# Start-up phase of the hybrid trunk: pre-norm weight broadcast, PE warm-up and the split of the first weight slab across engines

A Trainium2 kernel in raw Bass, reviewed for correctness before it was run.

## The reference

~~~python
import jax, jax.numpy as jnp
from jax import lax
import numpy as np
D_MODEL = 1024
BATCH = 1
SEQ = 512
DEPTH = 2
N_MIXERS = 2
SSD_EXPAND = 2
D_INNER = SSD_EXPAND * D_MODEL
HEAD_DIM = 64
N_SSD_HEADS = D_INNER // HEAD_DIM
N_SSD_GROUPS = 4
HEADS_PER_GROUP = N_SSD_HEADS // N_SSD_GROUPS
D_STATE = 128
SSD_CONV = 4
CHUNK = 128
D_XBC = D_INNER + 2 * N_SSD_GROUPS * D_STATE
D_IN_PROJ = D_INNER + D_XBC + N_SSD_HEADS
DT_MIN = 1e-3
DT_MAX = 1e-1
A_MIN = 1.0
A_MAX = 16.0
POOL_WINDOWS = (2, 4, 8, 16)
N_POOL_GROUPS = len(POOL_WINDOWS)
POOL_GROUP_DIM = D_MODEL // N_POOL_GROUPS
D_FF = 2816
FFN_CONV = 3
EPS = 1e-6
kernel_name = 'hybrid_ssd_pool_convffn_trunk'
def rms_norm(x, w):
    xf = x.astype(jnp.float32)
    xf = xf * lax.rsqrt(jnp.mean(xf * xf, axis=-1, keepdims=True) + EPS)
    return (xf * w.astype(jnp.float32)).astype(x.dtype)
def causal_depthwise_conv(x, w, b):
    k = w.shape[0]
    y = lax.conv_general_dilated(x, w[:, None, :].astype(x.dtype), window_strides=(1,),
                                 padding=[(k - 1, 0)],
                                 dimension_numbers=('NWC', 'WIO', 'NWC'),
                                 feature_group_count=x.shape[-1])
    return y + b.astype(x.dtype)
def segsum_decay(a_cum):
    q = a_cum.shape[-1]
    mask = jnp.tril(jnp.ones((q, q), dtype=bool))
    diff = a_cum[..., :, None] - a_cum[..., None, :]
    return jnp.exp(jnp.where(mask, diff, -jnp.inf))
def ssd_chunked(xh, dt, a, bm, cm):
    b, l, h, p = xh.shape
    g, n = bm.shape[2], bm.shape[3]
    r = h // g
    nc = l // CHUNK
    xf = xh.astype(jnp.float32).reshape(b, nc, CHUNK, g, r, p)
    dtc = dt.reshape(b, nc, CHUNK, g, r)
    bc = bm.astype(jnp.float32).reshape(b, nc, CHUNK, g, n)
    cc = cm.astype(jnp.float32).reshape(b, nc, CHUNK, g, n)
    a_dt = jnp.moveaxis(dtc * a.reshape(g, r), 2, -1)
    a_cum = jnp.cumsum(a_dt, axis=-1)
    xdt = xf * dtc[..., None]
    decay = segsum_decay(a_cum)
    cb = jnp.einsum('bclgn,bcsgn->bcgls', cc, bc)
    y_diag = jnp.einsum('bcgls,bcgrls,bcsgrp->bclgrp', cb, decay, xdt)
    decay_to_end = jnp.exp(a_cum[..., -1:] - a_cum)
    states = jnp.einsum('bcsgn,bcgrs,bcsgrp->bcgrpn', bc, decay_to_end, xdt)
    chunk_decay = jnp.exp(a_cum[..., -1])
    def step(carry, inp):
        st, dec = inp
        return carry * dec[..., None, None] + st, carry
    h0 = jnp.zeros((b, g, r, p, n), jnp.float32)
    _, prev = lax.scan(step, h0, (jnp.moveaxis(states, 1, 0), jnp.moveaxis(chunk_decay, 1, 0)))
    prev = jnp.moveaxis(prev, 0, 1)
    y_off = jnp.einsum('bclgn,bcgrpn,bcgrl->bclgrp', cc, prev, jnp.exp(a_cum))
    return (y_diag + y_off).reshape(b, l, h, p)
def ssd_mixer(u, w_in, conv_w, conv_b, dt_bias, a_log, d_skip, norm_w, w_out):
    b, l, _ = u.shape
    zxbcdt = u @ w_in.astype(u.dtype)
    z, xbc, dt = jnp.split(zxbcdt, [D_INNER, D_INNER + D_XBC], axis=-1)
    xbc = jax.nn.silu(causal_depthwise_conv(xbc, conv_w, conv_b))
    xs, bm, cm = jnp.split(xbc, [D_INNER, D_INNER + N_SSD_GROUPS * D_STATE], axis=-1)
    xh = xs.reshape(b, l, N_SSD_HEADS, HEAD_DIM)
    bm = bm.reshape(b, l, N_SSD_GROUPS, D_STATE)
    cm = cm.reshape(b, l, N_SSD_GROUPS, D_STATE)
    dt = jax.nn.softplus(dt.astype(jnp.float32) + dt_bias.astype(jnp.float32))
    a = -jnp.exp(a_log.astype(jnp.float32))
    y = ssd_chunked(xh, dt, a, bm, cm)
    y = y + d_skip.astype(jnp.float32)[:, None] * xh.astype(jnp.float32)
    y = y.reshape(b, l, D_INNER) * jax.nn.silu(z.astype(jnp.float32))
    yg = y.reshape(b, l, N_SSD_GROUPS, D_INNER // N_SSD_GROUPS)
    yg = yg * lax.rsqrt(jnp.mean(yg * yg, axis=-1, keepdims=True) + EPS)
    y = (yg.reshape(b, l, D_INNER) * norm_w.astype(jnp.float32)).astype(u.dtype)
    return y @ w_out.astype(u.dtype)
def pool_mixer(u, w_pool, scale):
    b, l, d = u.shape
    uf = u.astype(jnp.float32)
    cs = jnp.pad(jnp.cumsum(uf, axis=1), ((0, 0), (1, 0), (0, 0)))
    pos = jnp.arange(1, l + 1, dtype=jnp.float32)[None, :, None]
    groups = []
    for k, w in enumerate(POOL_WINDOWS):
        cg = cs[..., k * POOL_GROUP_DIM:(k + 1) * POOL_GROUP_DIM]
        lagged = jnp.pad(cg, ((0, 0), (w - 1, 0), (0, 0)))[:, :l]
        mean = (cg[:, 1:] - lagged) / jnp.minimum(pos, float(w))
        groups.append(mean - uf[..., k * POOL_GROUP_DIM:(k + 1) * POOL_GROUP_DIM])
    mixed = jnp.stack(groups, axis=2)
    out = jnp.einsum('blgc,gcd->blgd', mixed, w_pool.astype(jnp.float32)).reshape(b, l, d)
    return (out * scale.astype(jnp.float32)).astype(u.dtype)
def conv_ffn(u, w_up, conv_w, conv_b, w_down):
    h = u @ w_up.astype(u.dtype)
    h = causal_depthwise_conv(h, conv_w, conv_b)
    gate, val = jnp.split(h, 2, axis=-1)
    return (jax.nn.silu(gate) * val) @ w_down.astype(u.dtype)
def setup_inputs(seed: int = 0) -> dict:
    key = jax.random.key(seed)
    ks = jax.random.split(key, 24)
    n_ssd = (DEPTH + N_MIXERS - 1) // N_MIXERS
    n_pool = DEPTH // N_MIXERS
    nrm = jax.random.normal
    x = nrm(ks[0], (BATCH, SEQ, D_MODEL), jnp.float32)
    ssd_w_in = nrm(ks[1], (n_ssd, D_MODEL, D_IN_PROJ), jnp.float32) * D_MODEL ** -0.5
    ssd_conv_w = nrm(ks[2], (n_ssd, SSD_CONV, D_XBC), jnp.float32) * SSD_CONV ** -0.5
    ssd_conv_b = nrm(ks[3], (n_ssd, D_XBC), jnp.float32) * 0.01
    u = jax.random.uniform(ks[4], (n_ssd, N_SSD_HEADS), jnp.float32)
    dt0 = jnp.exp(u * (np.log(DT_MAX) - np.log(DT_MIN)) + np.log(DT_MIN))
    ssd_dt_bias = dt0 + jnp.log(-jnp.expm1(-dt0))
    ssd_a_log = jnp.log(jax.random.uniform(ks[5], (n_ssd, N_SSD_HEADS), jnp.float32, A_MIN, A_MAX))
    ssd_d = 1.0 + 0.1 * nrm(ks[6], (n_ssd, N_SSD_HEADS), jnp.float32)
    ssd_norm_w = 1.0 + 0.1 * nrm(ks[7], (n_ssd, D_INNER), jnp.float32)
    ssd_w_out = nrm(ks[8], (n_ssd, D_INNER, D_MODEL), jnp.float32) * D_INNER ** -0.5
    pool_w = nrm(ks[9], (n_pool, N_POOL_GROUPS, POOL_GROUP_DIM, POOL_GROUP_DIM), jnp.float32) * POOL_GROUP_DIM ** -0.5
    pool_scale = 1.0 + 0.1 * nrm(ks[10], (n_pool, D_MODEL), jnp.float32)
    ffn_w_up = nrm(ks[11], (DEPTH, D_MODEL, 2 * D_FF), jnp.float32) * D_MODEL ** -0.5
    ffn_conv_w = nrm(ks[12], (DEPTH, FFN_CONV, 2 * D_FF), jnp.float32) * FFN_CONV ** -0.5
    ffn_conv_b = nrm(ks[13], (DEPTH, 2 * D_FF), jnp.float32) * 0.01
    ffn_w_down = nrm(ks[14], (DEPTH, D_FF, D_MODEL), jnp.float32) * D_FF ** -0.5
    norm_mix_pre = 1.0 + 0.1 * nrm(ks[15], (DEPTH, D_MODEL), jnp.float32)
    norm_mix_post = 1.0 + 0.1 * nrm(ks[16], (DEPTH, D_MODEL), jnp.float32)
    norm_ffn_pre = 1.0 + 0.1 * nrm(ks[17], (DEPTH, D_MODEL), jnp.float32)
    norm_ffn_post = 1.0 + 0.1 * nrm(ks[18], (DEPTH, D_MODEL), jnp.float32)
    return {'x': x, 'ssd_w_in': ssd_w_in, 'ssd_conv_w': ssd_conv_w, 'ssd_conv_b': ssd_conv_b,
            'ssd_dt_bias': ssd_dt_bias, 'ssd_a_log': ssd_a_log, 'ssd_d': ssd_d,
            'ssd_norm_w': ssd_norm_w, 'ssd_w_out': ssd_w_out, 'pool_w': pool_w,
            'pool_scale': pool_scale, 'ffn_w_up': ffn_w_up, 'ffn_conv_w': ffn_conv_w,
            'ffn_conv_b': ffn_conv_b, 'ffn_w_down': ffn_w_down, 'norm_mix_pre': norm_mix_pre,
            'norm_mix_post': norm_mix_post, 'norm_ffn_pre': norm_ffn_pre,
            'norm_ffn_post': norm_ffn_post}
def reference(x, ssd_w_in, ssd_conv_w, ssd_conv_b, ssd_dt_bias, ssd_a_log, ssd_d,
              ssd_norm_w, ssd_w_out, pool_w, pool_scale, ffn_w_up, ffn_conv_w, ffn_conv_b,
              ffn_w_down, norm_mix_pre, norm_mix_post, norm_ffn_pre, norm_ffn_post):
    for i in range(DEPTH):
        j = i // N_MIXERS
        h = rms_norm(x, norm_mix_pre[i])
        if i % N_MIXERS == 0:
            mix = ssd_mixer(h, ssd_w_in[j], ssd_conv_w[j], ssd_conv_b[j], ssd_dt_bias[j],
                            ssd_a_log[j], ssd_d[j], ssd_norm_w[j], ssd_w_out[j])
        else:
            mix = pool_mixer(h, pool_w[j], pool_scale[j])
        x = x + rms_norm(mix, norm_mix_post[i])
        f = conv_ffn(rms_norm(x, norm_ffn_pre[i]), ffn_w_up[i], ffn_conv_w[i], ffn_conv_b[i],
                     ffn_w_down[i])
        x = x + rms_norm(f, norm_ffn_post[i])
    return x
_drawn_inputs = setup_inputs
def setup_inputs(seed=0):
    import zlib
    import numpy as np
    out = dict(_drawn_inputs(seed))
    spreads = {}
    factors = {'ssd_conv_b': 4.5, 'ffn_conv_b': 5.133}
    for name, (base, spread) in spreads.items():
        noise = np.random.default_rng([zlib.crc32(name.encode()), seed]).standard_normal(out[name].shape)
        drawn = base * np.exp(spread * noise) if base else spread * noise
        out[name] = __import__('jax').numpy.asarray(drawn.astype(out[name].dtype))
    for name, factor in factors.items():
        out[name] = (out[name] * factor).astype(out[name].dtype)
    return out
~~~

## The kernel before

This version passed the check below.

Parts that the change does not touch are left out, as marked.

~~~python
from contextlib import ExitStack
import concourse.bass as bass
from concourse import mybir
F32 = mybir.dt.float32
F32R = mybir.dt.float32r
ALU = mybir.AluOpType
ACT = mybir.ActivationFunctionType
P = 128
EPS = 1e-6
POOL_WINDOWS = (2, 4, 8, 16)
EDGE = 16
def hybrid_trunk(nc, x, ssd_w_in, ssd_conv_w, ssd_conv_b, ssd_dt_bias, ssd_a_log, ssd_d, ssd_norm_w,
                 ssd_w_out, pool_w, pool_scale, ffn_w_up, ffn_conv_w, ffn_conv_b, ffn_w_down,
                 norm_mix_pre, norm_mix_post, norm_ffn_pre, norm_ffn_post, out):
    T, D = x.shape[1:]
    DB = D // P
    NCH = T // P
    HALF = T // 2
    D_INNER = ssd_w_out.shape[1]
    IB = D_INNER // P
    HEADS = ssd_a_log.shape[1]
    G = 4
    HPG = HEADS // G
    HD = D_INNER // HEADS
    D_XBC = ssd_conv_w.shape[2]
    CB = D_XBC // P
    SSD_TAPS = ssd_conv_w.shape[1]
    D_FF = ffn_w_down.shape[1]
    FB = D_FF // P
    FFN_TAPS = ffn_conv_w.shape[1]
    QPG = IB // G
    OFF = [(0, 1), (0, 2), (0, 3), (1, 2), (1, 3), (2, 3)]
    assert (T, DB, NCH, IB, HPG, HD, CB, FB) == (512, 8, 4, 16, 8, 64, 24, 22)
    SLAB = 2 * D
    BC_SLABS = (CB - IB) // 2
    X_SLABS = IB // 2
    Z_SLABS = IB // 2
    OUT_SLABS = IB // 2
    UP_SLABS = FB
    DOWN_SLABS = FB // 2
    S_BC = 0
    S_X = S_BC + BC_SLABS
    S_Z = S_X + 1
    S_OUT = S_X + X_SLABS + Z_SLABS
    S_UP = [S_OUT + OUT_SLABS, 0]
    S_DOWN = [S_UP[0] + UP_SLABS, 0]
    S_POOL = S_DOWN[0] + DOWN_SLABS
# ... lines 48 to 57 left out
    ROWS = {}
# ... lines 59 to 63 left out
    PAR_ROWS = at
    PAR_TILES = (PAR_ROWS + P - 1) // P
# ... lines 66 to 79 left out
    with ExitStack() as ctx:
        def sb(name, shape, dt=F32, scope=ctx):
            return scope.enter_context(nc.sbuf_tensor(name, shape, dt))
        def sem(name):
            return ctx.enter_context(nc.semaphore(name))
        bank = ctx.enter_context(nc.psum_tensor("bank", [P, 8, T], F32))
        xres = sb("xres", [P, NCH, D])
        h_hi = sb("h_hi", [P, DB, T], F32R)
        h_lo = sb("h_lo", [P, DB, T], F32R)
        raw = [sb(f"raw{s}", [P, SLAB]) for s in range(2)]
        w_hi = [sb(f"w_hi{s}", [P, SLAB], F32R) for s in range(2)]
        w_lo = [sb(f"w_lo{s}", [P, SLAB], F32R) for s in range(2)]
        par = sb("par", [P, PAR_TILES * P])
        ident = sb("ident", [P, P])
        upper = sb("upper", [P, P])
        ones = sb("ones", [P, P])
        eps = sb("eps", [P, 32])
        tmp = sb("tmp", [P, 4, T])
        pre_b = sb("pre_b", [P, D])
        post_b = sb("post_b", [P, D])
        ss_f, rms_f, rr_f = (sb(n, [P, 4, NCH]) for n in ("ss_f", "rms_f", "rr_f"))
# ... lines 101 to 104 left out
        KB = 256
# ... lines 106 to 109 left out
        with ExitStack() as scope:
# ... lines 111 to 119 left out
            SM = [P, NCH, HEADS]
# ... lines 121 to 138 left out
        with ExitStack() as scope:
            sb("gap_w", [P, 8], scope=scope)
            wf_hi = [sb(f"wf_hi{s}", [P, SLAB], F32R, scope=scope) for s in range(2)]
            wf_lo = [sb(f"wf_lo{s}", [P, SLAB], F32R, scope=scope) for s in range(2)]
            sb("gap_f", [P, 16 * KB - 8], scope=scope)
            stage = sb("stage", [P, NCH, D], scope=scope)
            post2_b = sb("post2_b", [P, D], scope=scope)
            pre2_b = sb("pre2_b", [P, D], scope=scope)
            pool_scale_b = sb("pool_scale_b", [P, D], scope=scope)
        with ExitStack() as scope:
            sb("gap_dt", [P, 64 * KB], scope=scope)
            wdt_raw = sb("wdt_raw", [P, DB, HEADS], scope=scope)
            wdt_hi = sb("wdt_hi", [P, DB, HEADS], F32R, scope=scope)
            wdt_lo = sb("wdt_lo", [P, DB, HEADS], F32R, scope=scope)
        ac_dram = nc.dram_tensor("ac_dram", (HEADS, T), F32, kind="Internal").ap()
        slab_in = [sem("slab_in0"), sem("slab_in1")]
        part_in, part_hi, part_lo = sem("part_in"), sem("part_hi"), sem("part_lo")
        hi_ready, lo_ready = sem("hi_ready"), sem("lo_ready")
        pool_scaled = sem("pool_scaled")
        blk_done, dt_mm, z_done = sem("blk_done"), sem("dt_mm"), sem("z_done")
        rows_used, f_done = sem("rows_used"), sem("f_done")
        consts, consts_step, win_ready = sem("consts"), sem("consts_step"), sem("win_ready")
        params_in, heads_loaded = sem("params_in"), sem("heads_loaded")
        par_T, par_ready = sem("par_T"), sem("par_ready")
        x_in = [sem(f"x_in{c}") for c in range(NCH)]
        pre_in, post_in, second_in = sem("pre_in"), sem("post_in"), sem("second_in")
        f_sq, f_rms, f_rr, t_ready, x_new = sem("f_sq"), sem("f_rms"), sem("f_rr"), sem("t_ready"), sem("x_new")
        x_sq, x_rms, x_rr, xn_ready = sem("x_sq"), sem("x_rms"), sem("x_rr"), sem("xn_ready")
        pre_spread, pre_kept, xn_half = sem("pre_spread"), sem("pre_kept"), sem("xn_half")
        tr_done, h_hi_ready, h_ready = sem("tr_done"), sem("h_hi_ready"), sem("h_ready")
        out_stored = sem("out_stored")
        half_done, half_sq, half_part, half_scaled, half_out = (sem("half_done"), sem("half_sq"), sem("half_part"),
                                                                sem("half_scaled"), sem("half_out"))
        wdt_in, wdt_hi_ready, wdt_ready = sem("wdt_in"), sem("wdt_hi_ready"), sem("wdt_ready")
        dt_feat_ready, dt_T = sem("dt_feat_ready"), sem("dt_T")
        dt_vec, dt_act, cum_ready, end_ready = sem("dt_vec"), sem("dt_act"), sem("cum_ready"), sem("end_ready")
        ac_rows_mm, ac_rows_ready, ac_stored = sem("ac_rows_mm"), sem("ac_rows_ready"), sem("ac_stored")
        rows_in, fs_in = [sem("rows_in0"), sem("rows_in1")], [sem("fs_in0"), sem("fs_in1")]
        conv_tap, conv_part, conv_done, conv_silu = sem("conv_tap"), sem("conv_part"), sem("conv_done"), sem("conv_silu")
        cb_mm, diag_ready, off_ready = sem("cb_mm"), sem("diag_ready"), sem("off_ready")
        x_tok_mm, xdt_ready, xde_ready = sem("x_tok_mm"), sem("xdt_ready"), sem("xde_ready")
        diff_ready, relu_ready, exp_ready, m_ready = sem("diff_ready"), sem("relu_ready"), sem("exp_ready"), sem("m_ready")
        fs_ready, yo_mm, yd_mm, gate_ready = sem("fs_ready"), sem("yo_mm"), sem("yd_mm"), sem("gate_ready")
        y_step, y_done = sem("y_step"), sem("y_done")
        ysq_ready, ysq_added, sum_mm = sem("ysq_ready"), sem("ysq_added"), sem("sum_mm")
        grms_ready, gs_ready = sem("grms_ready"), sem("gs_ready")
        yn_ready, y_hi_ready, y_ready = sem("yn_ready"), sem("y_hi_ready"), sem("y_ready")
        gate_silu, u_ready, act_hi_ready, act_ready = sem("gate_silu"), sem("u_ready"), sem("act_hi_ready"), sem("act_ready")
        PRIMED = {
            "vector": [u_ready, act_ready],
        }
        def prime(eng, name):
            for s in PRIMED[name]:
                eng.sem_inc(s, 1)
        def col(name, i):
            c = ROWS[name] + i
            return par[:, c:c + 1] if isinstance(i, int) else par[:, bass.ds(c, 1)]
# ... lines 196 to 201 left out
        def chunked(ap, n=P):
            return ap.rearrange("p (c l) -> p c l", l=n)
        def cs(c):
            return slice(c * P, (c + 1) * P)
        ASIDE = {S_UP[0]: 0, S_UP[0] + 1: 1, S_POOL: 0, S_UP[1]: 1}
        def w_parts(n, i=0):
            if isinstance(i, int) and n + 2 * i in ASIDE:
                return wf_hi[ASIDE[n + 2 * i]], wf_lo[ASIDE[n + 2 * i]]
            return w_hi[n % 2], w_lo[n % 2]
        def load(sp, n, source, view, i=0):
            if n >= 2:
                sp.wait_ge(lo_ready, n - 1 + 2 * i)
            sp.dma_start(view(raw[n % 2]), source).then_inc(slab_in[n % 2], 16)
        def split_hi(act, n, i=0, freed=None):
            act.wait_ge(slab_in[n % 2], 16 * (n // 2 + 1) + 16 * i)
            if freed is not None:
                act.wait_ge(*freed)
            act.activation(w_parts(n, i)[0][:], raw[n % 2][:], ACT.Copy).then_inc(hi_ready, 1)
        def split_lo(dve, n, i=0):
            dve.wait_ge(hi_ready, n + 1 + 2 * i)
            hi, lo = w_parts(n, i)
            dve.tensor_tensor(lo[:], raw[n % 2][:], hi[:].bitcast(F32), ALU.subtract).then_inc(lo_ready, 1)
        FIRST_PART = slice(0, SLAB // 2)
        LAST_PART = slice(SLAB // 2, SLAB)
        def first_load(sp, source):
            rows = by_cols(raw[0])
            sp.dma_start(rows[:, 0:DB // 2, :], source[:, 0:DB // 2, :]).then_inc(part_in, 16)
            sp.dma_start(rows[:, DB // 2:, :], source[:, DB // 2:, :]).then_inc(slab_in[0], 16)
        def first_part_hi(act):
            act.wait_ge(part_in, 16)
            act.activation(w_hi[0][:, FIRST_PART], raw[0][:, FIRST_PART], ACT.Copy).then_inc(part_hi, 1)
        def last_part_hi(dve):
            dve.wait_ge(slab_in[0], 16)
            dve.tensor_copy(w_hi[0][:, LAST_PART], raw[0][:, LAST_PART]).then_inc(hi_ready, 1)
        def first_part_lo(dve):
            dve.wait_ge(part_hi, 1)
            dve.tensor_tensor(w_lo[0][:, FIRST_PART], raw[0][:, FIRST_PART], w_hi[0][:, FIRST_PART].bitcast(F32),
                              ALU.subtract).then_inc(part_lo, 1)
        def last_part_lo(dve):
            dve.wait_ge(hi_ready, 1)
            dve.wait_ge(part_lo, 1)
            dve.tensor_tensor(w_lo[0][:, LAST_PART], raw[0][:, LAST_PART], w_hi[0][:, LAST_PART].bitcast(F32),
                              ALU.subtract).then_inc(lo_ready, 1)
        def three_passes(pe, dst, wh, wl, xh, xl, first, last, **kw):
            pe.matmul(dst, wh, xh, start=first, stop=False, **kw)
            pe.matmul(dst, wh, xl, start=False, stop=False, **kw)
            return pe.matmul(dst, wl, xh, start=False, stop=last, **kw)
        def block_product(pe, dst, slot, j):
            wh, wl, c = by_cols(w_hi[slot]), by_cols(w_lo[slot]), slice(j * P, (j + 1) * P)
            for k in range(DB):
                mm = three_passes(pe, dst, wh[:, k, c], wl[:, k, c], h_hi[:, k, :], h_lo[:, k, :],
                                  k == 0, k == DB - 1)
            return mm
        def f_view(c):
            return bank[:, 2 * c:2 * c + 2, :].rearrange("p b n -> p (b n)")
        def f_stats_act(act, u, c):
            at = 4 * u + c + 1
            act.wait_ge(f_done, at)
            act.activation(stage[:, c, :], f_view(c), ACT.Square, accum_out=ss_f[:, u, c:c + 1]).then_inc(f_sq, 1)
            act.wait_ge(f_sq, at)
            act.activation(rms_f[:, u, c:c + 1], ss_f[:, u, c:c + 1], ACT.Sqrt, bias=eps[:, 0:1],
                           scale=1.0 / D).then_inc(f_rms, 1)
        LAST = NCH - 1
        HALVES = [slice(0, T), slice(T, 2 * T)]
        def last_stats_act(act):
            at = 4 * 4
            act.wait_ge(half_done, 1)
            act.activation(stage[:, LAST, HALVES[0]], bank[:, 2 * LAST, :], ACT.Square,
                           accum_out=ss_f[:, 3, LAST:LAST + 1]).then_inc(half_sq, 1)
# ... lines 271 to 329 left out
        PAR_BANK, IDLE_BANK, PRE_BANK = 3, 0, 2
        def feature_bank(v, c, j):
            return (4 + 2 * (c % 2) if v == 0 else 2 * c) + j
        def transposes_pe(pe, v, c):
            if (v, c) != (0, 0):
                pe.wait_ge(xn_ready, 4 * v + c + 1)
            if v == 0 and c >= 2:
                pe.wait_ge(h_ready, 2 * (c - 2) + 2)
            for j in range(2):
                if (v, c) == (0, 0):
                    pe.wait_ge(*((xn_half, 1) if j == 0 else (xn_ready, 1)))
                for q in range(4):
                    mm = pe.transpose(bank[:, feature_bank(v, c, j), cs(q)], stage[:, c, cs(4 * j + q)], ident[:])
                mm.then_inc(tr_done, 1)
        def features_act(act, v, c):
            for j in range(2):
                act.wait_ge(tr_done, 8 * v + 2 * c + j + 1)
                act.activation(h_hi[:, 4 * j:4 * j + 4, cs(c)], chunked(bank[:, feature_bank(v, c, j), :]),
                               ACT.Copy).then_inc(h_hi_ready, 1)
        def features_dve(dve, v, c):
            for j in range(2):
                dve.wait_ge(h_hi_ready, 8 * v + 2 * c + j + 1)
                dve.tensor_tensor(h_lo[:, 4 * j:4 * j + 4, cs(c)], chunked(bank[:, feature_bank(v, c, j), :]),
                                  h_hi[:, 4 * j:4 * j + 4, cs(c)].bitcast(F32), ALU.subtract).then_inc(h_ready, 1)
        def keep_busy_pe(pe, n):
            for _ in range(n):
                pe.transpose(bank[:, IDLE_BANK, 0:P], ident[:], ident[:])
        def spread_pre_pe(pe):
            pe.wait_ge(pre_in, 16)
            for j in range(2):
                pe.matmul(bank[:, PRE_BANK + j, :], ones[0:1, :], pre_b[0:1, j * T:(j + 1) * T], start=True,
                          stop=True).then_inc(pre_spread, 1)
        def pre_view():
            return bank[:, PRE_BANK:PRE_BANK + 2, :].rearrange("p b n -> p (b n)")
        def keep_pre_act(act):
            act.wait_ge(xn_ready, 2)
            act.activation(pre_b[:, :], pre_view(), ACT.Copy).then_inc(pre_kept, 1)
        def first_scale_dve(dve):
            dve.wait_ge(x_rms, 1)
            dve.reciprocal(rr_x[:, 0, 0:1], rms_x[:, 0, 0:1]).then_inc(x_rr, 1)
            dve.wait_ge(x_rr, 1)
            for j, done in enumerate((xn_half, xn_ready)):
                dve.wait_ge(pre_spread, j + 1)
                dve.scalar_tensor_tensor(stage[:, 0, j * T:(j + 1) * T], xres[:, 0, j * T:(j + 1) * T],
                                         rr_x[:, 0, 0:1], bank[:, PRE_BANK + j, :], ALU.mult,
                                         ALU.mult).then_inc(done, 1)
        def params_pe(pe):
            pe.wait_ge(params_in, 16 * len(par_pieces))
            pe.wait_ge(pre_kept, 1)
            for t in range(PAR_TILES):
                mm = pe.transpose(bank[:, PAR_BANK, cs(t)], par_rows[:, t, :], ident[:])
            mm.then_inc(par_T, 1)
        def first_slab_hi(pe, n, part):
            if n == 0 and part == 0:
                pe.wait_ge(part_hi, 1)
            elif n == 0 or part == 0:
                pe.wait_ge(hi_ready, n + 1)
        def first_slab_lo(pe, n, part):
            if n == 0 and part == 0:
                pe.wait_ge(part_lo, 1)
            elif n == 0 or part == 0:
                pe.wait_ge(lo_ready, n + 1)
# ... lines 392 to 431 left out
        BC_BANK = [0, 1, 2, 3, 4, 5, 6, 1]
# ... lines 433 to 460 left out
        DT_STEPS = 16
        def dt_feat_act(act):
            act.wait_ge(dt_mm, 1)
            act.activation(sq[0:HEADS, :], bank[0:HEADS, 7, :], ACT.Copy).then_inc(dt_feat_ready, 1)
        def dt_chain_act(act):
            act.wait_ge(heads_loaded, 48)
# ... lines 467 to 473 left out
        def ac_rows_act(act):
            act.wait_ge(ac_rows_mm, 1)
            act.activation(gate[0:HEADS, :], bank[0:HEADS, 7, :], ACT.Copy).then_inc(ac_rows_ready, 1)
        def dt_decays_act(act):
            act.wait_ge(cum_ready, 1)
            act.activation(a_cum[:], small(bank[:, 2, 0:NCH * HEADS]), ACT.Copy).then_inc(dt_act, 1)
            act.activation(chunk_decay[:], small(bank[:, 3, 0:NCH * HEADS]), ACT.Exp).then_inc(dt_act, 1)
            act.wait_ge(dt_vec, DT_STEPS)
# ... lines 482 to 525 left out
        def dt_split_act(act):
            act.wait_ge(wdt_in, 16)
            act.activation(wdt_hi[:], wdt_raw[:], ACT.Copy).then_inc(wdt_hi_ready, 1)
        def dt_split_dve(dve):
            dve.wait_ge(wdt_hi_ready, 1)
# ... lines 531 to 542 left out
        def dt_sums_pe(pe):
            pe.wait_ge(dt_vec, 13)
            for c in range(NCH):
                mm = pe.matmul(bank[0:HEADS, 7, cs(c)], a_dt[:, c, :], upper[:], start=True, stop=True)
            mm.then_inc(ac_rows_mm, 1)
            pe.wait_ge(conv_done, 4)
            rhs = a_dt[:].rearrange("p c h -> p (c h)")
            pe.matmul(bank[:, 2, 0:NCH * HEADS], upper[:], rhs, start=True, stop=True)
            pe.matmul(bank[:, 3, 0:NCH * HEADS], ones[:], rhs, start=True, stop=True).then_inc(cum_ready, 1)
        X_BANK, Z_BANK, TOK_BANK, YO_BANK, YD_BANK = 1, 4, 5, 6, 7
        CB_BANK = [0, 2, 3, 3]
        CB_AT = [0, 0, 0, 2 * P]
        SUM_BANK = [0, 0, 0, 2]
# ... lines 556 to 568 left out
        def cb_pe(pe, g):
# ... lines 570 to 579 left out
            for c in range(NCH):
                n = T - c * P
                mm = pe.matmul(bank[:, CB_BANK[c], CB_AT[c]:CB_AT[c] + n], xbc[:, IB + g, cs(c)],
                               xbc[:, IB + G + g, c * P:T], start=True, stop=True)
            mm.then_inc(cb_mm, 1)
        def off_act(act, g):
# ... lines 586 to 589 left out
            for j, (i, b, n) in enumerate(((0, 0, 3), (3, 2, 2), (5, 3, 1))):
                act.wait_ge(diag_ready, 3 * g + j + 1)
                act.activation(off[:, i:i + n, :], chunked(bank[:, b, P:P + n * P]), ACT.Copy).then_inc(off_ready, 1)
        def diag_dve(dve, g):
            dve.wait_ge(cb_mm, g + 1)
# ... lines 595 to 616 left out
        def sums_pe(pe, g):
# ... lines 618 to 628 left out
            for part in parts:
                mm = pe.matmul(bank[:, SUM_BANK[g], :], ones[:], part[:, :], start=part is parts[0],
                               stop=part is parts[-1])
            mm.then_inc(sum_mm, 1)
        def y_pe(pe, p):
# ... lines 634 to 648 left out
            for c in range(NCH):
                for h in range(2):
                    mm = pe.matmul(bank[h * HD:(h + 1) * HD, YD_BANK, cs(c)],
                                   xdt[:, c * P + h * HD:c * P + (h + 1) * HD], decay[:, p % 2, h, cs(c)],
                                   start=True, stop=True)
            mm.then_inc(yd_mm, 1)
        def scan_pe(pe, k):
# ... lines 656 to 688 left out
        def square_act(act, p):
# ... lines 690 to 694 left out
            else:
                if p > 1:
                    act.wait_ge(ysq_added, squares_added(p))
                act.activation(sq[:, :], xbc[:, p, :], ACT.Square).then_inc(ysq_ready, 1)
        def add_squares_pool(pool, p):
            pool.wait_ge(ysq_ready, p + 1)
            if squares_added(p):
                pool.wait_ge(ysq_added, squares_added(p))
            pool.tensor_tensor(sq_sum[:, :], sq_sum[:, :], sq[:, :], ALU.add).then_inc(ysq_added, 1)
        def rms_act(act, g):
            act.wait_ge(sum_mm, g + 1)
# ... lines 706 to 708 left out
        def y_hi_act(act, s):
# ... lines 710 to 712 left out
            else:
                act.wait_ge(cb_mm, G)
            act.activation(y_hi[s % 2][:, :, :], xbc[:, 2 * s:2 * s + 2, :], ACT.Copy).then_inc(y_hi_ready, 1)
        def scan_act(act, k):
            n = S_X + 2 + k
# ... lines 718 to 840 left out
        def first_rows(pe, n, xs, banks_read):
            for c in range(NCH):
                if c == 2:
                    pe.wait_ge(*banks_read)
                mm = rows_chunk(pe, n, xs, c, first=True)
            mm.then_inc(rows_used, 1)
        def next_rows(pe, n, xs):
# ... lines 848 to 859 left out
        def last_rows(pe, n, xs, ready, chunk0=None, chunk1=None, halved=False):
# ... lines 861 to 864 left out
            for c in range(2):
                rows_chunk(pe, n + 1, xs[1], c, last=True).then_inc(f_done, 1)
            rows_chunk(pe, n, xs[0], 2)
            rows_chunk(pe, n + 1, xs[1], 2, last=True).then_inc(f_done, 1)
            if chunk0 is not None:
                chunk0()
# ... lines 871 to 873 left out
            else:
                rows_chunk(pe, n + 1, xs[1], 3, last=True, between=chunk1).then_inc(f_done, 1)
        def out_xs(s):
            return [(y_hi[s % 2][:, k, :], y_lo[s % 2][:, k, :]) for k in range(2)]
# ... lines 878 to 928 left out
        def up_act(act, l, i):
# ... lines 930 to 948 left out
            for j in range(2):
                act.wait_ge(u_ready, 1 + FB * l + j + 1 + 2 * i)
                act.activation(act_hi[:, bass.ds(2 * i + j, 1), :].rearrange("p a l -> p (a l)"),
                               tmp[:, 2 + j, :], ACT.Copy).then_inc(act_hi_ready, 1)
        def up_dve(dve, l, i):
            for s in range(2):
# ... lines 955 to 973 left out
        def pool_mix_pe(pe, c):
# ... lines 975 to 977 left out
            for j in range(2):
                for q in range(4):
                    b, at = 4 * j + q, q * P
                    w = b // 2
                    if c == 0:
                        pe.matmul(bank[:, j, at:at + EDGE], stage[:, 0, cs(b)], win_first[:, w, :],
                                  start=True, stop=True)
                        mm = pe.matmul(bank[:, j, at + EDGE:at + P], stage[:, 0, cs(b)], win_main[:, w, EDGE:],
                                       start=True, stop=True)
                    else:
                        pe.matmul(bank[:, 2 * c + j, at:at + P], stage[:, c, cs(b)], win_main[:, w, :],
                                  start=True, stop=False)
                        mm = pe.matmul(bank[:, 2 * c + j, at:at + EDGE], stage[:, c - 1, cs(b)], win_carry[:, w, :],
                                       start=False, stop=True)
                mm.then_inc(tr_done, 1)
        def pool_group_pe(pe, c):
# ... lines 994 to 1005 left out
        def pool_weights_dve(dve):
            dve.wait_ge(slab_in[S_POOL % 2], 16 * (S_POOL // 2 + 1))
            dve.wait_ge(second_in, 48)
            w = by_group(raw[S_POOL % 2])
            scale = pool_scale_b[:, :].rearrange("p (g n) -> p g n", g=G).unsqueeze(2).to_broadcast([P, G, 2, HALF])
            dve.tensor_tensor(w, w, scale, ALU.mult).then_inc(pool_scaled, 1)
        def row_of(src, l):
            return src[l:l + 1, :].to_broadcast([P, D])
        def load_params(eng, pieces):
            for t, r, n, src in pieces:
                if t == PAR_TILES - 1:
                    eng.wait_ge(consts, 1)
                eng.dma_start(par_rows[r:r + n, t, :], src).then_inc(params_in, 16)
        block = ctx.enter_context(nc.Block())
        @block.sync
        def _(sp):
# ... lines 1022 to 1036 left out
            sp.wait_ge(xn_ready, 4)
            sp.dma_start(pre_b[:, :], row_of(norm_ffn_pre, 0)).then_inc(pre_in, 16)
            def mixer_slab(n):
                j = (n - S_X) // 2
# ... lines 1041 to 1064 left out
            for l in range(2):
# ... lines 1066 to 1069 left out
                if l == 0:
                    sp.wait_ge(t_ready, 4)
                    sp.dma_start(post_b[:, :], row_of(norm_ffn_post, 0)).then_inc(post_in, 16)
                    sp.wait_ge(xn_ready, 8)
                    sp.dma_start(pre_b[:, :], row_of(norm_mix_pre, 1)).then_inc(pre_in, 16)
                else:
                    sp.wait_ge(t_ready, 8)
# ... lines 1077 to 1083 left out
                    sp.wait_ge(rows_used, 6 + 8)
                    for tile, src, row in ((pool_scale_b, pool_scale, 0), (post2_b, norm_mix_post, 1),
                                           (pre2_b, norm_ffn_pre, 1)):
                        sp.dma_start(tile[:, :], row_of(src, row)).then_inc(second_in, 16)
                    load(sp, S_POOL, w_pool_slab, by_group)
            for c in range(LAST):
                sp.wait_ge(x_new, 12 + c + 1)
                sp.dma_start(out_chunks[c], xres[:, c, :]).then_inc(out_stored, 16)
            for h in range(2):
                sp.wait_ge(half_out, h + 1)
                sp.dma_start(out_chunks[LAST][:, HALVES[h]], xres[:, LAST, HALVES[h]]).then_inc(out_stored, 16)
            sp.wait_ge(out_stored, 16 * (LAST + 2))
        @block.gpsimd
        def _(pool):
            n = [0]
            def step(ins):
                n[0] += 1
                ins.then_inc(consts_step, 1)
                pool.wait_ge(consts_step, n[0])
            pool.memset(par_rows[:, PAR_TILES - 1, :], 0.0).then_inc(consts, 1)
            pool.memset(eps[:], EPS).then_inc(consts, 1)
            step(pool.memset(ident[:], 0.0))
            pool.affine_select(out=ident[:], in_=ident[:], compare_op=ALU.not_equal, fill=1.0, base=0,
                               pattern=[[-1, P]], channel_multiplier=1).then_inc(consts, 1)
            step(pool.memset(ones[:], 1.0))
            pool.affine_select(out=upper[:], in_=ones[:], compare_op=ALU.is_ge, fill=0.0, base=0,
                               pattern=[[1, P]], channel_multiplier=-1).then_inc(consts, 1)
            pool.wait_ge(consts, 4)
            for g, w in enumerate(POOL_WINDOWS):
                step(pool.memset(win_main[:, g, :], 1.0 / w))
                step(pool.memset(win_first[:, g, :], 1.0 / w))
                step(pool.memset(win_carry[:, g, :], 1.0 / w))
                for t in range(w - 1):
                    step(pool.memset(win_first[:, g, t:t + 1], 1.0 / (t + 1)))
                for tile, n_t in ((win_main, P), (win_first, EDGE)):
                    step(pool.affine_select(out=tile[:, g, :], in_=tile[:, g, :], compare_op=ALU.is_ge, fill=0.0,
                                            base=0, pattern=[[1, n_t]], channel_multiplier=-1))
                    step(pool.affine_select(out=tile[:, g, :], in_=tile[:, g, :], compare_op=ALU.is_ge, fill=0.0,
                                            base=w - 1, pattern=[[-1, n_t]], channel_multiplier=1))
                    step(pool.tensor_tensor(tile[:, g, :], tile[:, g, :], ident[:, 0:n_t], ALU.subtract))
                step(pool.affine_select(out=win_carry[:, g, :], in_=win_carry[:, g, :], compare_op=ALU.is_ge,
                                        fill=0.0, base=-(P + 1 - w), pattern=[[-1, EDGE]], channel_multiplier=1))
            pool.sem_inc(win_ready, 1)
            for p in range(IB - 1):
                if p % QPG:
                    add_squares_pool(pool, p)
        @block.tensor
        def _(pe):
            pe.wait_ge(consts, 4)
            keep_busy_pe(pe, 4)
            spread_pre_pe(pe)
            keep_busy_pe(pe, 4)
            transposes_pe(pe, 0, 0)
            transposes_pe(pe, 0, 1)
            keep_busy_pe(pe, 4)
            first_blocks_pe(pe, 0, S_BC, {(0, 1): [lambda: params_pe(pe)], (0, 2): [lambda: transposes_pe(pe, 0, 2)],
                                          (1, 1): [lambda: transposes_pe(pe, 0, 3)]})
            dt_product_pe(pe)
            for n in range(4, X0):
                block_pe(pe, n, S_BC + n // 2)
                if n == 4:
                    dt_transpose_pe(pe)
                if n == 6:
                    dt_sums_pe(pe)
                    pe.wait_ge(conv_done, 2)
            cb_pe(pe, 0)
            pe.wait_ge(conv_done, X0 - 1)
            block_pe(pe, X0, S_X)
            pe.wait_ge(conv_done, X0)
            block_pe(pe, X0 + 1, S_X)
            x_tok_pe(pe, 0)
            for k in range(IB):
                scan_pe(pe, k)
            out_open_pe(pe)
            out_pe(pe)
            first_blocks_pe(pe, 1, S_UP[0], {(0, 2): [lambda: transposes_pe(pe, 1, 2)],
                                             (1, 1): [lambda: transposes_pe(pe, 1, 3)]})
            up_pe(pe, 0, 1)
            with pe.Fori(2, UP_SLABS // 2) as i:
                up_pe(pe, 0, i)
            down_pe(pe, 0, lambda: pool_mix_pe(pe, 0))
            pool_mix_pe(pe, 1)
            pool_group_pe(pe, 0)
            pool_mix_pe(pe, 2)
            pool_group_pe(pe, 1)
            pool_mix_pe(pe, 3)
            transposes_pe(pe, 3, 0)
            pool_group_pe(pe, 2)
            transposes_pe(pe, 3, 1)
            pool_group_pe(pe, 3)
            first_blocks_pe(pe, 3, S_UP[1], {(1, 1): [lambda: transposes_pe(pe, 3, 2), lambda: transposes_pe(pe, 3, 3)]})
            up_pe(pe, 1, 1)
            with pe.Fori(2, UP_SLABS // 2) as i:
                up_pe(pe, 1, i)
            down_pe(pe, 1)
        @block.scalar
        def _(act):
            act.dma_start(pre_b[0:1, :], norm_mix_pre[0:1, :]).then_inc(pre_in, 16)
            load_params(act, par_pieces[:4])
            act.wait_ge(consts, 4)
            root_table_act(act)
            x_stats_act(act, 0, 0)
            x_stats_act(act, 0, 1)
            first_part_hi(act)
            features_act(act, 0, 0)
            features_act(act, 0, 1)
            keep_pre_act(act)
            x_stats_act(act, 0, 2)
            act.wait_ge(hi_ready, 1)
            split_hi(act, 1)
            x_stats_act(act, 0, 3)
            features_act(act, 0, 2)
            features_act(act, 0, 3)
            dt_split_act(act)
            tap_act(act, 0)
            tap_act(act, 1)
            silu_act(act, 0)
            split_hi(act, 2, 0, (blk_done, 2))
            tap_act(act, 2)
            silu_act(act, 1)
            tap_act(act, 3)
            silu_act(act, 2)
            dt_feat_act(act)
            split_hi(act, 3, 0, (blk_done, 4))
            silu_act(act, 3)
            tap_act(act, 4)
            dt_chain_act(act)
            silu_act(act, 4)
            tap_act(act, 5)
            split_hi(act, S_X, 0, (blk_done, 6))
            ac_rows_act(act)
            dt_decays_act(act)
# ... lines 1216 to 1267 left out
            x_stats_act(act, 2, 3)
            f_stats_act(act, 2, 0)
            features_act(act, 2, 2)
            x_stats_act(act, 3, 0)
            f_stats_act(act, 2, 1)
            split_hi(act, S_UP[1] + 1, 0, (f_done, 8))
            features_act(act, 2, 3)
            x_stats_act(act, 3, 1)
            features_act(act, 3, 0)
            features_act(act, 3, 1)
            f_stats_act(act, 2, 2)
            f_stats_act(act, 2, 3)
            x_stats_act(act, 3, 2)
            x_stats_act(act, 3, 3)
            features_act(act, 3, 2)
            features_act(act, 3, 3)
            split_hi(act, S_UP[1] + 2, 0)
            up_act(act, 1, 0)
            up_act(act, 1, 1)
            with act.Fori(2, UP_SLABS // 2) as i:
                up_act(act, 1, i)
            for s in range(1, DOWN_SLABS):
                split_hi(act, S_DOWN[1] + s, 0, down_freed(1, s))
            for c in range(LAST):
                f_stats_act(act, 3, c)
            last_stats_act(act)
        @block.vector
        def _(dve):
            prime(dve, "vector")
            ffn_pre0, mix_pre1, ffn_pre1 = (pre_in, 32), (pre_in, 48), (second_in, 48)
            mix_post0, ffn_post0, ffn_post1 = (post_in, 16), (post_in, 32), (post_in, 48)
            first_scale_dve(dve)
            scale_dve(dve, 0, 1, pre_view(), (pre_spread, 2))
            last_part_hi(dve)
            features_dve(dve, 0, 0)
            features_dve(dve, 0, 1)
            first_part_lo(dve)
            last_part_lo(dve)
            dve.wait_ge(pre_kept, 1)
            scale_dve(dve, 0, 2, pre_b, (pre_kept, 1))
            dve.wait_ge(par_T, 1)
            dve.tensor_copy(par[:, :], bank[:, PAR_BANK, :]).then_inc(par_ready, 1)
            split_lo(dve, 1)
            scale_dve(dve, 0, 3, pre_b, (pre_kept, 1))
            features_dve(dve, 0, 2)
            features_dve(dve, 0, 3)
            dt_split_dve(dve)
            taps_dve(dve, 0)
            taps_dve(dve, 1)
            split_lo(dve, 2)
            taps_dve(dve, 2)
            taps_dve(dve, 3)
            split_lo(dve, 3)
            taps_dve(dve, 4)
            dt_chain_dve(dve)
            taps_dve(dve, 5)
            split_lo(dve, S_X)
            dt_to_end_dve(dve)
            end_factors_dve(dve)
            taps_dve(dve, 6)
            taps_dve(dve, 7)
            split_lo(dve, S_Z)
            diag_dve(dve, 0)
            diff_dve(dve, 0)
            taps_dve(dve, X0)
# ... lines 1333 to 1347 left out
            post_norm_dve(dve, 0, 1, post_b, mix_post0)
            scale_dve(dve, 1, 0, pre_b, ffn_pre0)
            residual_dve(dve, 0, 1)
            split_lo(dve, S_UP[0] + 1)
            scale_dve(dve, 1, 1, pre_b, ffn_pre0)
            post_norm_dve(dve, 0, 2, post_b, mix_post0)
            features_dve(dve, 1, 0)
            features_dve(dve, 1, 1)
            residual_dve(dve, 0, 2)
            post_norm_dve(dve, 0, 3, post_b, mix_post0)
            scale_dve(dve, 1, 2, pre_b, ffn_pre0)
            residual_dve(dve, 0, 3)
            scale_dve(dve, 1, 3, pre_b, ffn_pre0)
            features_dve(dve, 1, 2)
            features_dve(dve, 1, 3)
# ... lines 1363 to 1373 left out
            post_norm_dve(dve, 1, 1, post_b, ffn_post0)
            scale_dve(dve, 2, 0, pre_b, mix_pre1)
            residual_dve(dve, 1, 1)
            scale_dve(dve, 2, 1, pre_b, mix_pre1)
            split_lo(dve, S_UP[1])
            renew_dve(dve, 1, 2, post_b, ffn_post0)
            features_dve(dve, 2, 0)
            scale_dve(dve, 2, 2, pre_b, mix_pre1)
            renew_dve(dve, 1, 3, post_b, ffn_post0)
            features_dve(dve, 2, 1)
            scale_dve(dve, 2, 3, pre_b, mix_pre1)
            renew_dve(dve, 2, 0, post2_b, ffn_pre1)
            features_dve(dve, 2, 2)
# ... lines 1387 to 1409 left out
_OUTPUT = (1, 512, 1024)
_INPUTS = ["x", "ssd_w_in", "ssd_conv_w", "ssd_conv_b", "ssd_dt_bias", "ssd_a_log", "ssd_d", "ssd_norm_w",
           "ssd_w_out", "pool_w", "pool_scale", "ffn_w_up", "ffn_conv_w", "ffn_conv_b", "ffn_w_down",
           "norm_mix_pre", "norm_mix_post", "norm_ffn_pre", "norm_ffn_post"]
def kernel(**inputs):
# ... lines 1415 to 1419 left out
    for name in _INPUTS:
        a = np.ascontiguousarray(inputs[name])
        arrays[f"in_{name}"] = a
        args.append(nc.dram_tensor(f"in_{name}", a.shape, mybir.dt.from_np(a.dtype), kind="ExternalInput").ap())
    args.append(nc.dram_tensor("result", _OUTPUT, F32, kind="ExternalOutput").ap())
# ... lines 1425 to 1427 left out
~~~

## The change

The change shortens the start of the kernel. The high half of the first part of weight slab 0 moves from ScalarE to VectorE, and its low half moves from VectorE to GpSimd, so that ScalarE reaches the first feature copies sooner and VectorE sheds a subtraction. The pre-norm row is spread with a full 128-row matmul over a zeroed `pre_b`, and the PE starts its warm-up transposes as soon as `ident` is built.

~~~diff
--- before.py
+++ after.py
@@ -163,9 +163,9 @@
         x_in = [sem(f"x_in{c}") for c in range(NCH)]
         pre_in, post_in, second_in = sem("pre_in"), sem("post_in"), sem("second_in")
         f_sq, f_rms, f_rr, t_ready, x_new = sem("f_sq"), sem("f_rms"), sem("f_rr"), sem("t_ready"), sem("x_new")
         x_sq, x_rms, x_rr, xn_ready = sem("x_sq"), sem("x_rms"), sem("x_rr"), sem("xn_ready")
-        pre_spread, pre_kept, xn_half = sem("pre_spread"), sem("pre_kept"), sem("xn_half")
+        pre_clear, pre_spread, pre_kept, xn_half = sem("pre_clear"), sem("pre_spread"), sem("pre_kept"), sem("xn_half")
         tr_done, h_hi_ready, h_ready = sem("tr_done"), sem("h_hi_ready"), sem("h_ready")
         out_stored = sem("out_stored")
         half_done, half_sq, half_part, half_scaled, half_out = (sem("half_done"), sem("half_sq"), sem("half_part"),
                                                                 sem("half_scaled"), sem("half_out"))
@@ -226,21 +226,20 @@
         def first_load(sp, source):
             rows = by_cols(raw[0])
             sp.dma_start(rows[:, 0:DB // 2, :], source[:, 0:DB // 2, :]).then_inc(part_in, 16)
             sp.dma_start(rows[:, DB // 2:, :], source[:, DB // 2:, :]).then_inc(slab_in[0], 16)
-        def first_part_hi(act):
-            act.wait_ge(part_in, 16)
-            act.activation(w_hi[0][:, FIRST_PART], raw[0][:, FIRST_PART], ACT.Copy).then_inc(part_hi, 1)
+        def first_part_hi(dve):
+            dve.wait_ge(part_in, 16)
+            dve.tensor_copy(w_hi[0][:, FIRST_PART], raw[0][:, FIRST_PART]).then_inc(part_hi, 1)
         def last_part_hi(dve):
             dve.wait_ge(slab_in[0], 16)
             dve.tensor_copy(w_hi[0][:, LAST_PART], raw[0][:, LAST_PART]).then_inc(hi_ready, 1)
-        def first_part_lo(dve):
-            dve.wait_ge(part_hi, 1)
-            dve.tensor_tensor(w_lo[0][:, FIRST_PART], raw[0][:, FIRST_PART], w_hi[0][:, FIRST_PART].bitcast(F32),
+        def first_part_lo(pool):
+            pool.wait_ge(part_hi, 1)
+            pool.tensor_tensor(w_lo[0][:, FIRST_PART], raw[0][:, FIRST_PART], w_hi[0][:, FIRST_PART].bitcast(F32),
                               ALU.subtract).then_inc(part_lo, 1)
         def last_part_lo(dve):
             dve.wait_ge(hi_ready, 1)
-            dve.wait_ge(part_lo, 1)
             dve.tensor_tensor(w_lo[0][:, LAST_PART], raw[0][:, LAST_PART], w_hi[0][:, LAST_PART].bitcast(F32),
                               ALU.subtract).then_inc(lo_ready, 1)
         def three_passes(pe, dst, wh, wl, xh, xl, first, last, **kw):
             pe.matmul(dst, wh, xh, start=first, stop=False, **kw)
@@ -356,9 +355,9 @@
                 pe.transpose(bank[:, IDLE_BANK, 0:P], ident[:], ident[:])
         def spread_pre_pe(pe):
             pe.wait_ge(pre_in, 16)
             for j in range(2):
-                pe.matmul(bank[:, PRE_BANK + j, :], ones[0:1, :], pre_b[0:1, j * T:(j + 1) * T], start=True,
+                pe.matmul(bank[:, PRE_BANK + j, :], ones[:], pre_b[:, j * T:(j + 1) * T], start=True,
                           stop=True).then_inc(pre_spread, 1)
         def pre_view():
             return bank[:, PRE_BANK:PRE_BANK + 2, :].rearrange("p b n -> p (b n)")
         def keep_pre_act(act):
@@ -1108,8 +1107,9 @@
             step(pool.memset(ones[:], 1.0))
             pool.affine_select(out=upper[:], in_=ones[:], compare_op=ALU.is_ge, fill=0.0, base=0,
                                pattern=[[1, P]], channel_multiplier=-1).then_inc(consts, 1)
             pool.wait_ge(consts, 4)
+            first_part_lo(pool)
             for g, w in enumerate(POOL_WINDOWS):
                 step(pool.memset(win_main[:, g, :], 1.0 / w))
                 step(pool.memset(win_first[:, g, :], 1.0 / w))
                 step(pool.memset(win_carry[:, g, :], 1.0 / w))
@@ -1128,12 +1128,13 @@
                 if p % QPG:
                     add_squares_pool(pool, p)
         @block.tensor
         def _(pe):
+            pe.wait_ge(consts, 3)
+            keep_busy_pe(pe, 9)
             pe.wait_ge(consts, 4)
-            keep_busy_pe(pe, 4)
             spread_pre_pe(pe)
-            keep_busy_pe(pe, 4)
+            keep_busy_pe(pe, 5)
             transposes_pe(pe, 0, 0)
             transposes_pe(pe, 0, 1)
             keep_busy_pe(pe, 4)
             first_blocks_pe(pe, 0, S_BC, {(0, 1): [lambda: params_pe(pe)], (0, 2): [lambda: transposes_pe(pe, 0, 2)],
@@ -1177,15 +1178,15 @@
                 up_pe(pe, 1, i)
             down_pe(pe, 1)
         @block.scalar
         def _(act):
+            act.wait_ge(pre_clear, 1)
             act.dma_start(pre_b[0:1, :], norm_mix_pre[0:1, :]).then_inc(pre_in, 16)
             load_params(act, par_pieces[:4])
             act.wait_ge(consts, 4)
             root_table_act(act)
             x_stats_act(act, 0, 0)
             x_stats_act(act, 0, 1)
-            first_part_hi(act)
             features_act(act, 0, 0)
             features_act(act, 0, 1)
             keep_pre_act(act)
             x_stats_act(act, 0, 2)
@@ -1292,17 +1293,18 @@
                 f_stats_act(act, 3, c)
             last_stats_act(act)
         @block.vector
         def _(dve):
+            dve.memset(pre_b[:, :], 0.0).then_inc(pre_clear, 1)
             prime(dve, "vector")
             ffn_pre0, mix_pre1, ffn_pre1 = (pre_in, 32), (pre_in, 48), (second_in, 48)
             mix_post0, ffn_post0, ffn_post1 = (post_in, 16), (post_in, 32), (post_in, 48)
             first_scale_dve(dve)
             scale_dve(dve, 0, 1, pre_view(), (pre_spread, 2))
+            first_part_hi(dve)
             last_part_hi(dve)
             features_dve(dve, 0, 0)
             features_dve(dve, 0, 1)
-            first_part_lo(dve)
             last_part_lo(dve)
             dve.wait_ge(pre_kept, 1)
             scale_dve(dve, 0, 2, pre_b, (pre_kept, 1))
             dve.wait_ge(par_T, 1)
~~~

## The check

The check is the build for the chip, then a run in the instruction-level simulator with its race detector on. The run must end, and the outputs must be finite and agree with the reference within bounds. The ways it can end:

A. it passes
B. a data race: two accesses to the same memory (SBUF, PSUM or DRAM) that nothing orders, a PSUM bank conflict among them
C. a semaphore race: a wait that different increments can meet, or an increment or clear that is not ordered with a wait and can change what the wait sees
D. deadlock or hang: instructions wait on each other for ever, whether the build finds the cycle, the simulator stops, or the run times out
E. NaN or inf turns up in an output or on the way
F. wrong values: finite, but they differ from the reference by more than the check allows
G. a read of memory that was never written or still holds another tile's data, or an access out of bounds
H. the build refuses the kernel: no space, an operand or instruction that the hardware rules do not allow, or a check of the builder such as low-precision accumulation
I. the chip stops the program with an error

## The review, before the run

**raw[0], the least trusted place.** Slab 0 sits in `raw[0]`. Its first part is now read by two engines: VectorE in `first_part_hi` and GpSimd in `first_part_lo`. The next writer is the DMA of slab 2, issued by `load(sp, 2, ...)`, whose only guard is `sp.wait_ge(lo_ready, n - 1 + 2 * i)`, that is `lo_ready >= 1`.

The first `lo_ready` increment comes from `last_part_lo` on VectorE. Before the change that function held `dve.wait_ge(part_lo, 1)`, so `lo_ready` 1 implied that both low halves had been taken. The change deletes that line and also moves the first half to another engine.

A path from GpSimd's subtraction to `lo_ready` 1 would have to pass through one of VectorE's earlier waits:
- `x_rms`, `x_rr` and `pre_spread` 2 do not involve `part_lo`.
- `part_in` and `slab_in[0]` are input DMAs.
- `h_hi_ready` 1 to 4 come from ScalarE, which follows `tr_done` 1 to 4. Those come from `transposes_pe(pe, 0, 0)` and `(0, 1)`, which the PE runs before `first_blocks_pe`.
- `hi_ready` 1 is VectorE's own.

The PE first waits on `part_lo` in `first_slab_lo(pe, 0, 0)`, which comes later. So nothing orders GpSimd's read of `raw[0][:, FIRST_PART]` before the DMA that overwrites it.

The sync queue could save this only if `load(2)` stood behind `sp.wait_ge(xn_ready, 4)`. That value follows `par_T`, and perhaps `part_lo`. Those sync lines are not shown. However, `mixer_slab` serves slabs from `S_X` = 4, so slabs 2 and 3 are most likely loaded above that wait. VectorE's order (`lo_ready` 1, `lo_ready` 2, `xn_ready` 4, `lo_ready` 3) fits this reading. GpSimd may well finish first in practice, but that is timing and not order.

**w_hi[0] and w_lo[0].** Slab 2 rewrites `w_hi[0]` after `(blk_done, 2)`. The PE reaches that only after waiting `part_hi` and `part_lo`, so GpSimd's read of `w_hi[0]` is covered. `split_lo(dve, 2)` follows `hi_ready` 3, so `w_lo[0]` is covered too. The two low-half writes are disjoint. Safe.

**pre_b.** The VectorE memset increments `pre_clear`. ScalarE waits for it before the row DMA, and the PE waits `pre_in` 16, so rows 1 to 127 are zero when read. `keep_pre_act` overwrites `pre_b` after `xn_ready` 2, which follows `pre_spread` 2. Safe.

**Numerics of the spread.** Each output is 1.0 times row 0 plus 127 products with zero, so the value is unchanged. All 128 rows are finite.

**consts.** The four increments all come from GpSimd in order: the `par_rows` memset, `eps`, `ident`, `upper`. Count 3 means `ident` is complete. `ones` is stepped before the fourth, and the PE waits 4 before using it. Waiting on an intermediate count was already done by `load_params`.

**hi_ready and lo_ready counts.** `hi_ready` 1 is VectorE's, and ScalarE waits for it before `split_hi(act, 1)`. `lo_ready` is still one per slab. `part_hi` and `part_lo` rise once each. No ambiguous wait.

**Deadlock.** GpSimd blocks on `part_hi`, which needs only x statistics, `pre_spread` and the part DMA. None of these needs GpSimd work after `consts` 4. The windows come later but are used far down. No cycle.

**PSUM.** Warm-up stays in bank 0 and the spread in banks 2 and 3, all written by the PE in program order. GpSimd touches SBUF only; the Trainium skill's page "PSUM — Partial Sum Buffer" forbids it PSUM.

**Build.** GpSimd now writes a float32r tile, which VectorE did before. This is a small risk. The copy into `w_hi` on VectorE has a precedent in `last_part_hi`.

Chances: A 14%, B 75%, C 3%, D 2%, E 1%, F 1%, G 1%, H 3%, I 0%.

Forecast: B

## The result

The version failed with a data race.

~~~text
RaceCondition: Single-core race (core 0)
WRITE(raw0) without proper synchronization with prior op READ(raw0) which is Pool instruction #12, but this WRITE is only synchronized with Pool instructions through #11. The current op is SDMA packets on HWDGE queue of SP (qSPDynamicHW) engines 0,1,2,3,4,5,6,7,8,9,10,11,12,13,14,15 (#16 on engine 0).
Prior Instruction I-366 :  PL TensorTensor wait:S[part_hi]>=1 out=[dt.float32r@w_lo0_set:[[2048, 128], [1, 1024]]] in=[dt.float32@raw0_set:[[2048, 128], [1, 1024]], dt.float32@w_hi0_set:[[2048, 128], [1, 1024]]] op=AluOpType.subtract  update:S[part_lo]++1
Current Instruction I-71 :  SP DMACopy wait:S[lo_ready]>=1 out=[dt.float32@raw0_set:[[2048, 128], [256, 8], [1, 256]]] in=[dt.float32@in_ssd_w_in_set+4608:[[5152, 128], [659456, 8], [1, 256]]] queue=qSPDynamicHW mode=Copy oob_is_err=True cce_op=AluOpType.bypass single_packet=False ant_dge_precooked=True  update:S[slab_in0]+=16
~~~

## The repair

A later version passed the same check. Against the failing version:

~~~diff
--- before.py
+++ after.py
@@ -233,18 +233,19 @@
         def last_part_hi(dve):
             dve.wait_ge(slab_in[0], 16)
             dve.tensor_copy(w_hi[0][:, LAST_PART], raw[0][:, LAST_PART]).then_inc(hi_ready, 1)
         def first_part_lo(pool):
             pool.wait_ge(part_hi, 1)
             pool.tensor_tensor(w_lo[0][:, FIRST_PART], raw[0][:, FIRST_PART], w_hi[0][:, FIRST_PART].bitcast(F32),
                               ALU.subtract).then_inc(part_lo, 1)
         def last_part_lo(dve):
             dve.wait_ge(hi_ready, 1)
+            dve.wait_ge(part_lo, 1)
             dve.tensor_tensor(w_lo[0][:, LAST_PART], raw[0][:, LAST_PART], w_hi[0][:, LAST_PART].bitcast(F32),
                               ALU.subtract).then_inc(lo_ready, 1)
         def three_passes(pe, dst, wh, wl, xh, xl, first, last, **kw):
             pe.matmul(dst, wh, xh, start=first, stop=False, **kw)
             pe.matmul(dst, wh, xl, start=False, stop=False, **kw)
             return pe.matmul(dst, wl, xh, start=False, stop=last, **kw)
         def block_product(pe, dst, slot, j):
             wh, wl, c = by_cols(w_hi[slot]), by_cols(w_lo[slot]), slice(j * P, (j + 1) * P)
             for k in range(DB):
~~~

## Why

**The fault.** Slab 0 lies in `raw[0]`, and the change moves both readers of its first half to other engines. `first_part_lo(pool)` on GpSimd now reads `raw[0][:, FIRST_PART]` and signals only with `.then_inc(part_lo, 1)`. In the same change, `last_part_lo` loses `dve.wait_ge(part_lo, 1)`.

The buffer is handed back through `lo_ready`. `load` does `sp.wait_ge(lo_ready, n - 1 + 2 * i)` and then overwrites `raw[n % 2]`. The message shows a DMA that waits for `S[lo_ready]>=1` and updates `slab_in0`. Only n = 2 with i = 0 gives that threshold on the even buffer, so the write is slab 2's load. Its output covers 8 × 256 = 2048 elements per partition. The GpSimd read is `[1, 1024]`, the first half of that range, so the two overlap.

**The missing edge.** `lo_ready` reaches 1 when VectorE finishes `last_part_lo`. After the change that instruction waits only for `hi_ready` 1, which VectorE itself raises in `last_part_hi`. The waits ahead of it in the vector program that are printed do not pass through `part_lo`. The features of chunks 0 and 1 come from PE transposes that stand before `first_blocks_pe`, while the PE's own wait on `part_lo` is in `first_slab_lo`.

The DMA can therefore be issued while GpSimd is still subtracting. The tool says the write is ordered with Pool instructions only "through #11", and the subtraction is #12. GpSimd's earlier work is covered because it increments `consts`, on which the PE and ScalarE wait. The subtraction has no such path to the sync queue.

Before the change both low halves ran on VectorE, and the wait on `part_lo` sat between them. `lo_ready` 1 then meant that both halves had been read. After the change, of the two low halves it covers the last one alone, while the load still takes it to mean the whole slab.

**The repair.** It puts back one line, `dve.wait_ge(part_lo, 1)` in `last_part_lo`. The chain is now GpSimd's subtraction, `part_lo`, VectorE's `last_part_lo`, `lo_ready` 1, slab 2's DMA. This is a true order and does not merely quiet the checker, because `part_lo` rises when the subtraction completes. It adds no cycle: GpSimd waits for `part_hi`, which VectorE raises in `first_part_hi`, earlier in its own program than `last_part_lo`. The later version passed the check.

**What is not involved.** The repaired version keeps the zeroed `pre_b`, `pre_clear`, the 128-row spread, the new warm-up counts, the high half on VectorE and the low half on GpSimd. Since it passes, none of these needed to be undone. GpSimd's float32r output passed the build as well.

**Not settled.** The run stopped at this race and shows no output values, so whether the GpSimd read would have finished first in that run is not shown. The sync program's lines around slab 2's load are left out above. The message shows the load's wait on `lo_ready` and that no earlier wait of that queue covered GpSimd's subtraction.

## On a chip

It could do harm: if slab 2's data landed before GpSimd had read the first half, the first half of `w_lo[0]` would hold slab 2's weights minus slab 0's high half instead of a small remainder, and the projection would be silently wrong. The code shows no order between the two, and the Trainium skill's big-picture architecture page calls unsynchronised access by independent engines to the same memory a real hazard. How often it would strike is not shown, since GpSimd can start once `part_hi` rises, while VectorE still has several instructions to finish before `lo_ready` rises.

## The review in hindsight

The review was right on the letter, the buffer, both instructions and the deleted line. The deciding step was to take the next writer of `raw[0]`, read its only visible guard, and ask what `lo_ready` 1 still implied: "So nothing orders GpSimd's read of `raw[0][:, FIRST_PART]` before the DMA that overwrites it." It reached this by listing VectorE's earlier waits and tracing each to its source, including the feature path through ScalarE and the PE, and did not stop at the missing line.

It also named one thing that it thought might have rescued the code, a sync-queue wait on `xn_ready` 4 ahead of slab 2's load, and judged it unlikely from the slab numbers and VectorE's order. The tool message shows that no earlier wait rescued the load, though not where the load stands in the sync program.

The suspicions it closed as safe, such as `pre_b`, the `consts` counts and deadlock, agree with the repaired version, which keeps all of them and passes.

## What to carry to other kernels

When work moves from one engine to another, take every buffer it reads and find the next writer and the semaphore that writer waits on. Then check that the semaphore still implies the moved read has finished. A wait between two instructions of one engine may look idle, but once one of the two runs elsewhere it can be the only link that carries the read's completion into the buffer's release. Do not remove it in the same change without tracing another path.
